# A change to a kernel

A Trainium2 kernel in raw Bass. Each change is traced through the code before it is run; then its result is given, and at the end why.

## The inputs

From the reference program:

~~~python
D_MODEL = 1024
BATCH = 1
SEQ = 512
DEPTH = 1
DEC_BATCH = 8
DEC_SEQ = 8
PAST_LEN = 2048
PAGE_SIZE = 128
R_HEAD_DIM = 64
R_HEADS = D_MODEL // (2 * R_HEAD_DIM)
R_WIDTH = R_HEADS * R_HEAD_DIM
DECAY_LORA = 64
AAA_LORA = 64
GATE_LORA = 128
LNX_EPS = 64e-5
F_HEAD_DIM = 64
F_HEADS = D_MODEL // (2 * F_HEAD_DIM)
F_WIDTH = F_HEADS * F_HEAD_DIM
Q_BLOCK = 128
N_EXPERTS = 64
TOP_K = 6
N_GROUPS = 8
TOPK_GROUPS = 4
EXPERT_FF = 256
SHARED_FF = 256
ROUTED_SCALE = 2.5
NORM_EPS = 1e-6
OFF_R = 0
OFF_K = OFF_R + R_WIDTH
OFF_V = OFF_K + R_WIDTH
OFF_WLO = OFF_V + R_WIDTH
OFF_ALO = OFF_WLO + DECAY_LORA
OFF_GLO = OFF_ALO + AAA_LORA
R_COLS = OFF_GLO + GATE_LORA
OFF_FQ = R_COLS
OFF_FK = OFF_FQ + F_WIDTH
OFF_FV = OFF_FK + F_WIDTH
OFF_FF = OFF_FV + F_WIDTH
OFF_GR = OFF_FF + F_HEADS
OFF_GF = OFF_GR + D_MODEL
IN_COLS = OFF_GF + D_MODEL
kernel_name = 'rwkv7_fox_moe_adaln_step'
F32 = jnp.float32
~~~

The reference program's inputs, by name, type and shape:

~~~text
x_prompt: float32 [1, 512, 1024]
x_sample: float32 [8, 8, 1024]
c_prompt: float32 [1, 1024]
c_sample: float32 [8, 1024]
cache_k: float32 [160, 128, 8, 64]
cache_v: float32 [160, 128, 8, 64]
cache_logf: float32 [160, 128, 8]
page_table: int32 [8, 16]
state_wkv: float32 [8, 8, 64, 64]
state_shift: float32 [8, 1024]
w_ada: float32 [1024, 6144]
b_ada: float32 [6144]
norm1_g: float32 [1024]
w_in: float32 [1024, 5384]
mu_shift: float32 [1792]
w0: float32 [512]
w_w2: float32 [64, 512]
a0: float32 [512]
w_a2: float32 [64, 512]
w_g2: float32 [128, 512]
k_k: float32 [512]
k_a: float32 [512]
r_k: float32 [8, 64]
lnx_w: float32 [512]
lnx_b: float32 [512]
b_f: float32 [8]
w_br_r: float32 [512, 1024]
w_br_f: float32 [512, 1024]
w_out: float32 [1024, 1024]
norm2_g: float32 [1024]
w_router: float32 [1024, 64]
e_bias: float32 [64]
w_exp_gate: float32 [64, 1024, 256]
w_exp_up: float32 [64, 1024, 256]
w_exp_down: float32 [64, 256, 1024]
w_sh_gate: float32 [1024, 256]
w_sh_up: float32 [1024, 256]
w_sh_down: float32 [256, 1024]
normf_g: float32 [1024]
~~~

## The kernel

This version passes the check below. Parts that the changes do not touch are left out, as marked.

~~~python
from contextlib import ExitStack
import numpy as np
import concourse.bass as bass
from concourse import mybir
ALU = mybir.AluOpType
ACT = mybir.ActivationFunctionType
AX = mybir.AxisListType
F32 = mybir.dt.float32
I32 = mybir.dt.int32
U32 = mybir.dt.uint32
D = 1024
DC = D // 128
# ... lines 13 to 16 left out
NT = NP_ + NSM
NTP = NP_ // 128
NTT = NTP + 1
# ... lines 20 to 31 left out
NE = 64
TOPK = 6
# ... lines 34 to 38 left out
NITER = NE // 2 + (NT * TOPK) // 128 + 3
# ... lines 40 to 50 left out
def tile_rows(i):
    return 128 if i < NTP else NSM
def build(nc, t, o):
    ctx = ExitStack()
    with ctx:
        ARENA = 53156
        arena = ctx.enter_context(nc.sbuf_tensor("arena", [128, ARENA], F32))
        psum = ctx.enter_context(nc.psum_tensor("psum", [128, 8, 512], F32))
        def view(off, *dims):
            n = int(np.prod(dims))
            assert off + n <= ARENA, (off, dims)
            a = arena[:, off:off + n]
            if len(dims) == 2:
                a = a.rearrange("p (a b) -> p a b", a=dims[0])
            elif len(dims) == 3:
                a = a.rearrange("p (a b c) -> p a b c", a=dims[0], b=dims[1])
            return a
        at = [0]
# ... lines 69 to 76 left out
        ident, ones = take(128), take(128)
        up_incl, up_strict, low_neg, blk64 = take(128), take(128), take(128), take(128)
        same = take(8, 128)
# ... lines 80 to 98 left out
        small_at = [at[0]]
        at[0] += 60
        CONST = at[0]
        def take_small(n):
            small_at[0] += n
            assert small_at[0] <= CONST
            return view(small_at[0] - n, n)
        hT = take(DC, NCOL)
        PM = take(RCH, NT)
# ... lines 108 to 114 stand in the diff
        table = view(end0, 132).bitcast(I32)[0:1]
        x_all = view(small0, NTT, D)
        bcast = view(small0 + NTT * D, 2, 2, D)
        PM0 = CONST + DC * NCOL
        part = [view(PM0 + 512 * k, 512) for k in range(2)]
        bada = view(PM0 + 1024, 2 * D)[0:1]
        gain1 = view(PM0 + 1024 + 2 * D, D)
        QKV0 = PM0 + RCH * NT
        cT = view(QKV0, NB + 1, DC)
# ... lines 124 to 127 left out
        slot2 = ring0 + 2 * DC * 512
# ... lines 129 to 135 left out
        Rb, Ub = view(ring0, H, HD), view(ring0 + 512, H, HD)
        Sst, S0 = view(ring0 + 1024, NPAIR, HD), view(ring0 + 1280, NPAIR, HD)
        TM = [[view(ring0 + 1536 + 384 * p, 3, 128) for p in range(NPAIR)],
              [view(PM0 + 12 * NT + 384 * p, 3, 128) for p in range(3)] + [view(small0 - 1024, 3, 128)]]
        AT0 = ring0 + 1536 + 1536
# ... lines 141 to 155 left out
        vpage = [view(ring0 + 2048 * k, 4, W) for k in range(5)]
        kpage = [view(PM0, 4, W), view(PM0 + 2048, 4, W), view(ring0 + 5 * 2048, 4, W)]
# ... lines 158 to 181 left out
        w_rt = view(small0 + 13312, DC, NE)
# ... lines 183 to 191 left out
        score, biased, masked = route(NTT, NE), route(NTT, NE), route(NTT, NE)
        top8, gtop, gscore, gmask, gpen = route(NTT, 8, 8), route(NTT, 8), route(NTT, 8), route(NTT, 8), route(NTT, 8)
        gidx_u, gidx = route(NTT * 8).bitcast(U32).rearrange("p (a b) -> p a b", a=NTT), route(NTT, 8)
        geq = route(NTT, 8, 4)
        etop, eidx_u, eidx = route(NTT, 8), route(NTT * 8).bitcast(U32).rearrange("p (a b) -> p a b", a=NTT), route(NTT, 8)
        onehot, prod = route(NTT, TOPK, NE), route(NTT, TOPK, NE)
        chosen, rank, over = route(NTT, NE), route(NTT, NE), route(NTT, NE)
        count, ntile, tile_end, tile_start, cmp_i = route(NE), route(NE), route(NE), route(NE), route(NE)
        wsum, valid, ebias = route(8), route(8), route(NE)
        posf = route(NTT, TOPK)
        item_f, item_i, n_i, iota_p = route(2), route(2).bitcast(I32), route(1).bitcast(I32), route(1)
        half_p = route(1)
        iota_r, row_of, item_of, payload = route(128), route(NTT * TOPK), route(NTT * TOPK), route(NTT * TOPK)
        slot_f = prod.rearrange("p i k e -> p (i k e)")[:, 0:4 * NITER].rearrange("p (a i) -> p a i", a=4)
        key, top_key = route(NE), route(8)
        wide, inv_width, width_rows = route(NE), route(NE), route(NE)
        sel2, nt2, end2, start2 = route(2, NE), route(2, NE), route(2, NE), route(2, NE)
# ... lines 209 to 214 stand in the diff
        slots3 = [s.rearrange("p (i k) -> p i k", k=2) for s in slots]
        g_idx, s_idx = [view(keep + 400 + 2 * k, 1).bitcast(I32) for k in range(2)], [view(keep + 404 + 2 * k, 1).bitcast(I32) for k in range(2)]
        itemD = scratch("itemD", (1, 136), I32)
        ykD = scratch("ykD", (NT * 8, D))
        hg = [view(small0, D), view(small0 + 3424, D)]
        hgT = [view(CONST + 2048 + 1024 * k, DC, 128) for k in range(2)]
        h2p = view(QKV0 + NTT * D, D)
        hgT_n = hgT[1].rearrange("p c s -> p (c s)")[:, 0:512].rearrange("p (c s) -> p c s", c=4)
        wgu = [view(ring0 + 6144 * k, 2, DC, EFF) for k in range(2)]
        wdn = [view(ring0 + 6144 * k + 4096, 2, D) for k in range(2)]
# ... lines 225 to 227 left out
        ykb = [view(off, TOPK, D) for off in (ring0, ring0 + 6144, CONST)]
# ... lines 229 to 235 left out
        blocks = [("ada", j) for j in range(4)] + [("in", j) for j in range(8)] + [("ada", j) for j in range(4, 12)] + [
            ("gate", OGR), ("gate", OGF), ("gate", OGR + 512), ("gate", OGF + 512), ("out", 0), ("out", 1), ("shared", 0), ("down", 0)]
# ... lines 238 to 255 left out
        c_landed, g_landed, x_landed, par_landed = sem("c_landed"), sem("g_landed"), sem("x_landed"), sem("par_landed")
# ... lines 257 to 265 left out
        v_ps, v_out, f_act, lf_done = sem("v_ps"), sem("v_out"), sem("f_act"), sem("lf_done")
# ... lines 267 to 269 left out
        order_dve, order_act, order_pool = sem("order_dve"), sem("order_act"), sem("order_pool")
# ... lines 271 to 296 left out
        lg_ps, chosen_done, slots_in, tables, slots_wide = sem("lg_ps"), sem("chosen_done"), sem("slots_in"), sem("tables"), sem("slots_wide")
        slot_set, items_stored, pool_route = sem("slot_set"), sem("items_stored"), sem("pool_route")
# ... lines 299 to 307 left out
        def n_items(eng):
            eng.wait_ge(items_stored, 32)
            return eng.value_load(itemD[0:1, 128:129], min_val=2 * ((NT * TOPK) // 128) - 4, max_val=2 * (NE // 2 + (NT * TOPK) // 128) - 4)
# ... lines 311 to 316 left out
        def halves(i):
            return [slice(0, 64), slice(64, 128)][0:tile_rows(i) // 64]
# ... lines 319 to 327 left out
        def _(sp):
# ... lines 329 to 335 left out
            def weights(n):
# ... lines 337 to 351 left out
                elif kind == "shared":
# ... lines 353 to 355 left out
                elif kind == "down":
                    slot, src = wdown, t['w_sh_down'].rearrange("(p c) n -> p c n", c=2)
# ... lines 358 to 360 left out
            load(bada, t['b_ada'].rearrange("(a n) -> a n", a=1)[:, 0:2 * D], g_landed)
            load(gain1, t['norm1_g'].rearrange("(a n) -> a n", a=1).broadcast_to([128, D]), g_landed)
# ... lines 363 to 380 left out
            for i in range(NTT):
                r = tile_rows(i)
# ... lines 383 to 458 left out
            load(gain2, t['norm2_g'].rearrange("(a n) -> a n", a=1).broadcast_to([128, D]), bc_landed)
            for k, j in enumerate((2, 3, 4)):
                load(bc2[:, k, 0, :], modD[0:1, j * D:j * D + D].broadcast_to([128, D]), bc_landed)
                for b in range(NB):
                    load(bc2[8 * b:8 * b + 8, k, 1, :],
                         modD[b + 1:b + 2, j * D:j * D + D].broadcast_to([8, D]), bc_landed)
            weights(25)
            weights(26)
            load(g2b[:, 0, :], modD[0:1, 5 * D:6 * D].broadcast_to([128, D]), x_landed)
            for b in range(NB):
                load(g2b[8 * b:8 * b + 8, 1, :], modD[b + 1:b + 2, 5 * D:6 * D].broadcast_to([8, D]), x_landed)
            load(nfb, t['normf_g'].rearrange("(a n) -> a n", a=1).broadcast_to([128, D]), x_landed)
            weights(27)
            for i in range(NTT):
                sp.wait_ge(h_ready, 5 + i + 1)
                store(h2D[128 * i:128 * i + tile_rows(i)], h2[0:tile_rows(i), i, :], mod_stored)
            load(ebias, t['e_bias'].rearrange("(a n) -> a n", a=1).broadcast_to([128, NE]), g_landed)
# ... lines 476 to 478 left out
            def expert(item):
                return sp.value_load(table[:, bass.ds(item, 1)], min_val=0, max_val=NE - 1)
# ... lines 481 to 483 left out
                         t[name][bass.ds(e, 1)].rearrange("e (p c) n -> p e (c n)", c=DC), gu_landed[u])
            def load_down(e, u):
                src = t['w_exp_down'][bass.ds(e, 1)]
                if u == 0:
                    load(wdn[0].rearrange("p c n -> p (c n)").unsqueeze(1), src.rearrange("e (p c) n -> p e (c n)", c=2), dn_landed[0])
                else:
                    load(wdn[1].unsqueeze(1), src.rearrange("e (c p) n -> p e c n", c=2), dn_landed[1])
            rest = n_items(sp)
            load(table[:, 0:128], itemD[0:1, 0:128], table_landed)
# ... lines 493 to 500 stand in the diff
                sp.wait_ge(sg_ps, 5 + i + 1)
                load_gate_up(e, 0)
                e1 = expert(i + 1)
                sp.wait_ge(sd_ps, 5 + i)
                load_down(e1, 1)
                e1 = expert(i + 3)
                sp.wait_ge(sg_ps, 5 + i + 2)
                load_gate_up(e1, 1)
                sp.wait_ge(sd_ps, 5 + i + 1)
                load_down(e, 0)
            e = expert(rest + 3)
            sp.wait_ge(sd_ps, 5 + rest + 2)
            load_down(e, 1)
# ... lines 514 to 516 left out
            for q, i in enumerate(yk_order):
                r = tile_rows(i)
                src = ykD.rearrange("(t k) d -> t k d", k=8)[128 * i:128 * i + r, 0:TOPK]
# ... lines 520 to 528 left out
            for q, i in enumerate(yk_order):
                sp.wait_ge(h_ready, 10 + q + 1)
                dst = o['y_prompt'][0, 128 * i:128 * i + 128] if i < NTP else o['y_sample'].rearrange("b t d -> (b t) d")
                store(dst, x1[0:tile_rows(i), i, :])
            sp.wait_ge(out_sem, 16 * 38)
        @block.gpsimd
        def _(pool):
# ... lines 536 to 543 left out
            def then(ins):
                n[0] += 1
                ins.then_inc(order_pool, 1)
                pool.wait_ge(order_pool, n[0])
# ... lines 548 to 551 left out
            then(pool.memset(ident, 0.0))
            pool.affine_select(out=ident, in_=ident, compare_op=ALU.not_equal, fill=1.0, base=0, pattern=[[-1, 128]],
# ... lines 554 to 573 left out
            for i in range(NTT):
                for m in range(min(levels(i), 6)):
                    for g in range(2):
# ... lines 577 to 584 left out
                        for sl in halves(i):
                            ins = pool.tensor_tensor(ML[g][sl], AT[i % 2][sl, 4 * g:4 * g + 4, sl],
                                                     level[sl, m, sl].unsqueeze(1).broadcast_to([64, 4, 64]), ALU.mult)
# ... lines 588 to 599 left out
                    page = pool.value_load(table[:, NPG * b + 4 * g + k:NPG * b + 4 * g + k + 1], min_val=0, max_val=159)
                    pool.dma_start(vpage[q % 5][:, k:k + 1, :], t['cache_v'].rearrange("n s h d -> n s (h d)")[bass.ds(page, 1)]
                                   .rearrange("n s c -> s n c")).then_inc(v_landed[q % 5], 16)
            pool.wait_ge(h_ready, 5 + NTT)
            then(pool.iota(iota_r, [[1, 128]], base=0, channel_multiplier=0, allow_small_or_imprecise_dtypes=True))
            then(pool.iota(iota_p, [[1, 1]], base=0, channel_multiplier=1, allow_small_or_imprecise_dtypes=True))
            then(pool.iota(payload.rearrange("p (i k) -> p i k", i=NTT), [[128 * 8, NTT], [1, TOPK]], base=1,
                           channel_multiplier=8, allow_small_or_imprecise_dtypes=True))
            then(pool.memset(half_p[0:64], 0.0))
# ... lines 609 to 615 stand in the diff
            pool.wait_ge(mod_stored, 16 * 8 + 16 * NTT)
            pool.wait_ge(slots_wide, 1)
            def gather(item, u, first=False):
                if not first:
                    pool.wait_ge(tr1, 22 + item - 1)
                pool.tensor_copy(g_idx[u], slots[u][:, bass.ds(item - u, 1)]).then_inc(idx_g, 1)
                pool.wait_ge(idx_g, item + 1)
                if u == 0:
                    pool.indirect_dma_start(hg[0], None, h2D, bass.IndirectOffsetOnAxis(g_idx[0], 0),
                                            bounds_check=item + (NT - 1), oob_is_err=False).then_inc(hg_landed[0], 16)
# ... lines 626 to 657 left out
        def _(act):
            n = [0]
            def then(ins):
                n[0] += 1
                ins.then_inc(order_act, 1)
                act.wait_ge(order_act, n[0])
# ... lines 664 to 672 left out
            for i in range(NTT):
                r = tile_rows(i)
# ... lines 675 to 677 left out
            for i in range(NTT + 1):
                T = tile_rows(i) if i < NTT else NB
# ... lines 680 to 706 left out
            act.activation(fT[0:H, NCOL // 2:], psum[0:H, 1, 0:NT - NCOL // 2], ACT.Identity, bias=bf_c[0:H, :]).then_inc(f_act, 1)
            act.wait_ge(f_act, 1)
            then(act.activation(fabs[0:H], fT[0:H], ACT.Abs))
            then(act.activation(fabs[0:H], fabs[0:H], ACT.Exp, scale=-1.0))
            act.activation(fabs[0:H], fabs[0:H], ACT.Ln, bias=1.0).then_inc(f_act, 1)
            act.wait_ge(mixed, RCH)
            done(act.activation(PM[0:64, 12, :], PM[0:64, 12, :], ACT.Tanh), lora_in)
            done(act.activation(PM[:, 13, :], PM[:, 13, :], ACT.Sigmoid), lora_in)
            for q in range(3 * NPAIR):
                act.wait_ge(lora_ps, q + 1)
                p, k = q // 3, q % 3
                for a, b, bank in ((0, NP_, 2 * (q % 3)), (NP_, NT, 2 * (q % 3) + 1)):
                    src = psum[:, bank, 0:b - a]
                    if k == 0:
                        ins = act.activation(LW[:, p, a:b], src, ACT.Sigmoid, bias=w0c[:, p:p + 1])
                    elif k == 1:
                        ins = act.activation(AA[:, p, a:b], src, ACT.Sigmoid, bias=a0c[:, p:p + 1])
# ... lines 724 to 777 left out
            def turned(i):
                T = tile_rows(i)
# ... lines 780 to 783 left out
            for i in range(NTT):
                T = tile_rows(i)
# ... lines 786 to 788 left out
                for m in range(1, levels(i)):
                    for g in range(2):
# ... lines 791 to 793 left out
                        sl = slice(64 if m == 6 else 0, T)
# ... lines 795 to 861 left out
            for b in range(NB + 1):
# ... lines 863 to 875 left out
                if b >= 1:
                    act.wait_ge(ot_ps, b)
                    for e in range(2):
                        sl, c0 = slice(64 * e, 64 * e + 64), NP_ + NS * (b - 1)
# ... lines 880 to 882 left out
            for m in range(DC):
                for k in range(2):
# ... lines 885 to 889 left out
                    act.activation(sg[k].rearrange("p (a s) -> p a s", a=2), psum[:, b0:b0 + 2, 0:NT // 2], ACT.Sigmoid).then_inc(mg_sg, 1)
            def turned_h2(i):
                T = tile_rows(i)
                for half in range(2):
                    act.wait_ge(tr1, 12 + 2 * i + half + 1)
                    src = psum[:, 4 + 2 * (i % 2) + half, 0:4 * T].rearrange("p (c s) -> p c s", c=4)
                    act.activation(hT[:, 4 * half:4 * half + 4, 128 * i:128 * i + T], src, ACT.Copy).then_inc(ev1, 1)
            for i in range(NTT):
                r = tile_rows(i)
                act.wait_ge(x1_done, NTT + i + 1)
                done(act.activation(h2[0:r, i, :], x1[0:r, i, :], ACT.Square, accum_out=ss[0:r, i:i + 1]), sq1)
                if i >= 1:
# ... lines 902 to 911 stand in the diff
                act.wait_ge(sg_ps, i + 1)
                if i >= 2:
                    act.wait_ge(sg_mul, i - 1)
                act.activation(sil_s[i % 2][0:T], psum[0:T, 4 + i % 2, 0:EFF], ACT.Silu).then_inc(sg_act, 1)
                act.wait_ge(sg_tr, i + 1)
                if i >= 2:
                    act.wait_ge(sd_ps, i - 1)
                act.activation(actT_s[i % 2][:, :, 0:T], psum[:, 6, 0:2 * T].rearrange("p (c s) -> p c s", c=2), ACT.Copy).then_inc(sg_at, 1)
                act.wait_ge(sd_ps, i + 1)
# ... lines 921 to 952 left out
            act.wait_ge(f_act, 2 + 2)
# ... lines 954 to 980 left out
            for q, i in enumerate(yk_order):
                for k in range(2 if q == 0 else 4):
                    ins = act.activation(mix[q][:, k, :], ident, ACT.Copy, scale=wsel[:, i, k:k + 1])
                ins.then_inc(mix_ready, 1)
            def squares(q, half):
                i = yk_order[q]
                r, c = tile_rows(i), slice(512 * half, 512 * half + 512)
                act.wait_ge(x1_done, 10 + 2 * q + half + 1)
                done(act.activation(junk3[0:r], x1[0:r, i, c], ACT.Square, scale=1.0 / 32, accum_out=sq_half[0:r, half, q:q + 1]), sq1)
            def root(q):
                r = tile_rows(yk_order[q])
# ... lines 992 to 1000 left out
        def _(dve):
            n = [0]
            def then(ins):
                n[0] += 1
                ins.then_inc(order_dve, 1)
                dve.wait_ge(order_dve, n[0])
# ... lines 1007 to 1017 left out
            then(dve.tensor_reduce(fold, ident.rearrange("p (g m) -> p m g", g=4), AX.X, ALU.add))
            then(dve.tensor_copy(fold_s.rearrange("p (b s) -> p b s", b=NB), fold[:, 1:NB + 1].unsqueeze(2).broadcast_to([128, NB, NS])))
# ... lines 1020 to 1050 left out
            then(dve.tensor_copy(head8[0:H], ident[0:H, 0:H].unsqueeze(2).broadcast_to([H, H, NS])))
            for a in (slice(0, 64), slice(64, 128)):
# ... lines 1053 to 1055 left out
            then(dve.tensor_reduce(eye64, ident.rearrange("p (e j) -> p j e", e=2), AX.X, ALU.add))
# ... lines 1057 to 1064 left out
            dve.wait_ge(g_landed, 32)
# ... lines 1066 to 1075 left out
            for i in range(NTT):
                r, kind = tile_rows(i), i // NTP
# ... lines 1078 to 1092 left out
            for i in range(NTT):
                dve.wait_ge(v_ps, i + 1)
                r = tile_rows(i)
                dve.tensor_copy(vtok[0:r, i, :], psum[0:r, 6 + i % 2, :]).then_inc(v_out, 1)
            dve.wait_ge(f_act, 2)
            dve.scalar_tensor_tensor(fT[0:H], fT[0:H], 0.0, fabs[0:H], ALU.min, ALU.subtract).then_inc(lf_done, 1)
            dve.wait_ge(lf_done, 1)
            dve.tensor_tensor_scan(cum[0:H, 0:NP_], ones[0:H, 0:1].broadcast_to([H, NP_]), fT[0:H, 0:NP_], 0.0, ALU.mult, ALU.add)
            then(dve.tensor_tensor_scan(cum[0:H, NP_:], segment[0:H, NP_:], fT[0:H, NP_:], 0.0, ALU.mult, ALU.add))
            done(dve.tensor_scalar(cum[0:H], cum[0:H], -1.0, None, ALU.mult), lf_done)
            for i in range(NTT):
                r = tile_rows(i)
# ... lines 1105 to 1107 left out
            for p in range(NPAIR):
# ... lines 1109 to 1113 left out
                then(dve.tensor_tensor(c3, c3, c_mid[:, p, :].unsqueeze(2).broadcast_to([128, NTP, 128]), ALU.subtract))
# ... lines 1115 to 1138 left out
            def masked_pairs(i, heads):
                T = tile_rows(i)
# ... lines 1141 to 1146 left out
            def level_added(i, m, g):
                T, heads = tile_rows(i), slice(4 * g, 4 * g + 4)
                if m == 0:
                    dve.wait_ge(p_ps, lv(i, 0, g))
                    idb = eye64[0:T].unsqueeze(1).broadcast_to([T, 4, 64])
# ... lines 1152 to 1171 left out
            def state_kept(i):
                dve.wait_ge(s_ps, i + 1)
                then(dve.tensor_tensor(Sst, S0, psum[:, 2, 0:256].rearrange("p (a t) -> p a t", a=NPAIR), ALU.add))
                done(dve.tensor_tensor(Sst, Sst, CC[:, :, 128 * i + 127:128 * i + 128].broadcast_to([128, NPAIR, HD]), ALU.mult), s_out)
            def state_scaled(i):
                if i == 0:
                    done(dve.memset(S0.rearrange("p a b -> p (a b)"), 0.0), s0_ready)
                else:
                    done(dve.tensor_tensor(S0, Sst, e_mid[:, :, i:i + 1].broadcast_to([128, NPAIR, HD]), ALU.mult), s0_ready)
# ... lines 1181 to 1209 left out
            own = same[0:NSM, 3, 0:NSM:NS].unsqueeze(2).broadcast_to([NSM, NB, HD])
            dve.wait_ge(u_out, NTP + 1)
            for h in range(H):
# ... lines 1213 to 1215 left out
                dve.tensor_tensor(xv.rearrange("s (b i) -> s b i", b=NB),
                                  TM[0][h // 2][0:NSM, 0, 64 * (h % 2):64 * (h % 2) + 64].unsqueeze(1).broadcast_to([NSM, NB, HD]), own, ALU.mult)
                done(dve.tensor_tensor(xu.rearrange("s (b i) -> s b i", b=NB),
                                       Ub[0:NSM, h].unsqueeze(1).broadcast_to([NSM, NB, HD]), own, ALU.mult), x_ready)
                if h % 2 == 1:
# ... lines 1221 to 1225 left out
                    done(dve.tensor_tensor(st3, st3, CC[:, p, NP_ + NS - 1:NT:NS].unsqueeze(2).broadcast_to([128, NB, HD]), ALU.mult), x_out)
# ... lines 1227 to 1252 left out
            def past_queries(p):
                if p == 0:
                    dve.wait_ge(ada_bc, 12)
                    then(dve.tensor_copy(head_rows[0:64], ident[0:64, 0:64].rearrange("p (b h) -> p b h", b=NB).unsqueeze(3)
                                         .broadcast_to([64, NB, H, NS])))
                    dve.wait_ge(out_sem, 16 * (1 + NPAIR * NB))
                then(dve.memset(qblk[p].rearrange("p b x -> p (b x)"), 0.0))
                for e in range(2):
                    sl = slice(64 * e, 64 * e + 64)
# ... lines 1262 to 1351 left out
            def added_out(q):
                i, half = q % NTT, q // NTT
                r, kind = tile_rows(i), i // NTP
                dve.wait_ge(xo_ps, q + 1)
                c = slice(512 * half, 512 * half + 512)
# ... lines 1357 to 1360 left out
            for i in range(NTT):
                added_out(NTT + i)
                r, kind = tile_rows(i), i // NTP
                dve.wait_ge(sq1, 5 + i + 1)
                dve.tensor_scalar(rstd[0:r, i:i + 1], ss[0:r, i:i + 1], 1.0 / D, EPS, ALU.mult, ALU.add).then_inc(ms1, 1)
                dve.wait_ge(sqrt1, 1 + i + 1)
                then(dve.reciprocal(rstd[0:r, i:i + 1], rstd[0:r, i:i + 1]))
                then(dve.scalar_tensor_tensor(h2p[0:r], x1[0:r, i, :], rstd[0:r, i:i + 1], bc2[0:r, 2, kind, :], ALU.mult, ALU.mult))
                done(dve.tensor_tensor(h2[0:r, i, :].rearrange("t (s p c) -> t p s c", s=2, c=4),
                                       h2p[0:r].rearrange("t (p s c) -> t p s c", s=2, c=4),
                                       bc2[0:r, 1, kind, :].rearrange("t (p s c) -> t p s c", s=2, c=4), ALU.add), h_ready)
            def shared_product(i):
                T = tile_rows(i)
                dve.wait_ge(sg_act, i + 1)
# ... lines 1375 to 1392 stand in the diff
            then(dve.tensor_reduce(gmask, geq, AX.X, ALU.add))
            then(dve.tensor_scalar(gpen, gmask, -1.0, BIG, ALU.add, ALU.mult))
            gm = [a.rearrange("p i g -> p (i g)").unsqueeze(2).broadcast_to([128, NTT * 8, 8]) for a in (gmask, gpen)]
            m3 = masked.rearrange("p i (g j) -> p (i g) j", g=8)
            then(dve.tensor_tensor(m3, biased.rearrange("p i (g j) -> p (i g) j", g=8), gm[0], ALU.mult))
            then(dve.tensor_tensor(m3, m3, gm[1], ALU.add))
            shared_product(0)
            for i in range(NTT):
                then(dve.max(etop[:, i, :], masked[:, i, :]))
                then(dve.max_index(eidx_u[:, i, :], etop[:, i, :], masked[:, i, :]))
            then(dve.tensor_copy(eidx, eidx_u))
            then(dve.tensor_tensor(onehot, iota64.unsqueeze(1).unsqueeze(1).broadcast_to([128, NTT, TOPK, NE]),
# ... lines 1405 to 1417 stand in the diff
            then(dve.scalar_tensor_tensor(key, count, float(NE), iota64, ALU.mult, ALU.subtract))
            then(dve.tensor_copy(cmp_i, key))
            for m in range(NE // 16):
                then(dve.max(top_key, cmp_i))
                if m < NE // 16 - 1:
                    then(dve.match_replace(cmp_i, top_key, cmp_i, -BIG))
            then(dve.tensor_scalar(sel2[:, 0, :], key, top_key[:, 7:8], None, ALU.is_ge))
            then(dve.tensor_scalar(sel2[:, 1, :], sel2[:, 0, :], -1.0, 1.0, ALU.mult, ALU.add))
            then(dve.tensor_scalar(inv_width, sel2[:, 1, :], 1.0 / 128, 1.0 / 128, ALU.mult, ALU.add))
# ... lines 1427 to 1431 left out
            then(dve.tensor_tensor(nt2, sel2, ntile.unsqueeze(1).broadcast_to([128, 2, NE]), ALU.mult))
            for k in range(2):
                ins = dve.tensor_tensor_scan(end2[:, k, :], ones[:, 0:NE], nt2[:, k, :], 0.0, ALU.mult, ALU.add)
# ... lines 1435 to 1438 left out
            then(dve.tensor_scalar(item_i, item_f, float(NE - 1), None, ALU.min))
            then(dve.tensor_tensor(item_f[:, 0:1], end2[:, 0, NE - 1:NE], end2[:, 1, NE - 1:NE], ALU.max))
            done(dve.tensor_scalar(n_i, item_f[:, 0:1], -2.0, 2.0, ALU.add, ALU.mult), tables)
            then(dve.tensor_tensor(start2, end2, nt2, ALU.subtract))
            shared_product(2)
            then(dve.tensor_scalar(start2[:, 1, :], start2[:, 1, :], float(NITER), None, ALU.add))
            then(dve.tensor_tensor(start2, start2, sel2, ALU.mult))
            then(dve.tensor_tensor(tile_start, start2[:, 0, :], start2[:, 1, :], ALU.add))
            then(dve.tensor_tensor(rank, rank, inv_width.unsqueeze(1).broadcast_to([128, NTT, NE]), ALU.mult))
# ... lines 1448 to 1451 left out
            then(dve.tensor_tensor(over, over, tile_start.unsqueeze(1).broadcast_to([128, NTT, NE]), ALU.add))
            then(dve.tensor_tensor(rank, rank, width_rows.unsqueeze(1).broadcast_to([128, NTT, NE]), ALU.mult))
            then(dve.tensor_tensor(rank, rank, over, ALU.add))
            then(dve.tensor_tensor(prod, onehot, rank.unsqueeze(2).broadcast_to([128, NTT, TOPK, NE]), ALU.mult))
            then(dve.tensor_reduce(posf, prod, AX.X, ALU.add))
            then(dve.tensor_scalar(valid, valid, -1.0, -float(NOWHERE), ALU.add, ALU.mult))
            then(dve.tensor_tensor(posf, posf, valid[:, 0:NTT].unsqueeze(2).broadcast_to([128, NTT, TOPK]), ALU.add))
            pos = posf.rearrange("p i k -> p (i k)")
            then(dve.tensor_scalar(row_of, pos, 1.0 / 256, -127.5 / 256, ALU.mult, ALU.add))
            then(dve.tensor_scalar(row_of, row_of, ROUND, None, ALU.add))
            then(dve.tensor_scalar(row_of, row_of, ROUND, None, ALU.subtract))
            then(dve.scalar_tensor_tensor(item_of, row_of, -256.0, pos, ALU.mult, ALU.add))
            for j in range(NTT * TOPK):
                if j >= 8:
                    dve.wait_ge(slot_set, j - 7)
                if j == 7:
                    shared_product(3)
# ... lines 1469 to 1475 stand in the diff
            for u in range(2):
                ins = dve.scalar_tensor_tensor(slot_f[:, u], found[u], -1.0, slot_f[:, u], ALU.add, ALU.add)
            then(ins)
            then(dve.tensor_scalar(slot_f[:, 2:4], slot_f[:, 0:2], 0.125, -0.4375, ALU.mult, ALU.add))
            then(dve.tensor_scalar(slot_f[:, 2:4], slot_f[:, 2:4], ROUND, None, ALU.add))
            then(dve.tensor_scalar(slot_f[:, 2:4], slot_f[:, 2:4], ROUND, None, ALU.subtract))
            for k in range(2):
                dve.tensor_copy(slots3[0][:, :, 1 - k], slot_f[:, 2 * k])
                ins = dve.scalar_tensor_tensor(slots3[1][:, :, 1 - k], slot_f[:, 2 * k + 1], 2.0, half_p.broadcast_to([128, NITER]), ALU.mult, ALU.add)
            ins.then_inc(slots_wide, 1)
            shared_product(4)
# ... lines 1487 to 1530 left out
            for i in yk_order:
                r, kind = tile_rows(i), i // NTP
                then(dve.tensor_tensor(h2[0:r, i, :], h2[0:r, i, :], g2b[0:r, kind, :], ALU.mult))
                then(dve.tensor_tensor(x1[0:r, i, :], x1[0:r, i, :], h2[0:r, i, :], ALU.add))
            def weighted(q, half):
                i = yk_order[q]
                r, kind, c = tile_rows(i), i // NTP, slice(512 * half, 512 * half + 512)
# ... lines 1538 to 1541 left out
                if q == 0:
                    then(dve.tensor_scalar(acc, y[0:r, 2, c], wsel[0:r, i, 2:3], None, ALU.mult))
                    for k in range(3, TOPK):
# ... lines 1545 to 1553 left out
            def normed(q):
                i = yk_order[q]
                r = tile_rows(i)
# ... lines 1557 to 1568 left out
        def _(pe):
            def landed(n):
                pe.wait_ge(w_landed[slot_of[n]], landed_at[n])
                return wring[slot_of[n]] if n < 27 else wdown
# ... lines 1573 to 1579 left out
            def ada_wide(j):
# ... lines 1581 to 1584 left out
                pe.matmul(psum[:, b0, :], fold[:, 0:1].broadcast_to([128, 128]), part[j % 2], start=True, stop=True)
# ... lines 1586 to 1597 left out
            pe.wait_ge(g_landed, 32)
# ... lines 1599 to 1606 left out
            for i in range(NTT + 1):
                T = tile_rows(i) if i < NTT else NB
# ... lines 1609 to 1612 left out
                for c in range(DC):
                    src = x_all[0:T, i, c::DC] if i < NTT else sstate[:, c::DC]
                    ins = pe.transpose(psum[:, 2 + 2 * (i % 2) + c // 4, T * (c % 4):T * (c % 4) + T], src, ident[0:T, 0:T])
# ... lines 1616 to 1635 left out
            for i in range(NTT):
                r = tile_rows(i)
# ... lines 1638 to 1646 left out
            for i in range(NTT):
                r = tile_rows(i)
                if i >= 2:
                    pe.wait_ge(lf_out, i - 1)
                for p in range(NPAIR):
                    pe.transpose(psum[0:r, 2 + i % 2, 128 * p:128 * p + 128], kT[:, p, 128 * i:128 * i + r], ident)
                pe.transpose(psum[0:r, 4 + i % 2, 0:H], fT[0:H, 128 * i:128 * i + r], ident[0:H, 0:H]).then_inc(kt_ps, 1)
# ... lines 1654 to 1656 left out
            pe.wait_ge(f_act, 1)
# ... lines 1658 to 1699 left out
            def turned(i, pairs):
                T = tile_rows(i)
                cols = slice(128 * i, 128 * i + T)
# ... lines 1703 to 1705 left out
                for p in pairs:
                    if p >= 2:
                        pe.wait_ge(tm_out, 4 * i + p - 1)
                    for k, src in enumerate((vT, khat, AA)):
                        ins = pe.transpose(psum[0:T, 2 + p % 2, 128 * k:128 * k + 128], src[:, p, cols], ident)
                    ins.then_inc(tm_ps, 1)
            def pairwise(i, heads):
                T = tile_rows(i)
                cols = slice(128 * i, 128 * i + T)
                for p in range(heads[0] // 2, heads[-1] // 2 + 1):
# ... lines 1716 to 1721 left out
                    for k, (a, b) in enumerate(((AA, KK), (AA, rho), (khat, KK), (khat, rho))):
                        for e, sl in enumerate((slice(0, 64), slice(64, 128))):
# ... lines 1724 to 1727 left out
            def level_products(i, m, g):
# ... lines 1729 to 1731 left out
                for k in range(4):
                    c = slice(64 * k, 64 * k + 64)
# ... lines 1734 to 1737 left out
                    for sl in halves(i):
                        ins = pe.matmul(psum[sl, 4 + g, c], ML[g][sl, k, :], TI[sl, 4 * g + k, 0, :] if m else ident[sl, sl],
# ... lines 1740 to 1756 left out
            def carried(i):
                cols = slice(128 * i, 128 * i + 128)
# ... lines 1759 to 1761 left out
                for p in range(NPAIR):
                    dst = [psum[:, 2 + e, 64 * p:64 * p + 64] for e in range(2)]
                    for e, sl in enumerate((slice(0, 64), slice(64, 128))):
                        pe.matmul(dst[e], KK[sl, p, cols], S0[sl, p, :], start=True, stop=False)
                    for e, sl in enumerate((slice(0, 64), slice(64, 128))):
# ... lines 1767 to 1774 left out
            def outputs_of(i):
                cols = slice(128 * i, 128 * i + 128)
                pe.wait_ge(u_out, i + 1)
                for p in range(NPAIR):
                    halves_ = [(2 * p + e, slice(64 * e, 64 * e + 64)) for e in range(2)]
# ... lines 1780 to 1787 left out
            def state_of(i):
                for p in range(NPAIR):
                    halves_ = [(2 * p + e, slice(64 * e, 64 * e + 64)) for e in range(2)]
# ... lines 1791 to 1833 left out
            for p in range(NPAIR):
                if p >= 2:
                    pe.wait_ge(st_out, p - 1)
                for b in range(NB):
                    ins = pe.transpose(psum[:, p % 2, 64 * b:64 * b + 64], state_rows(p, b), ident[0:HD, 0:HD])
                ins.then_inc(st_ps, 1)
            pe.wait_ge(st_out, NPAIR)
            for p in range(NPAIR):
                for b in range(NB):
                    for e in range(2):
                        sl, c0 = slice(64 * e, 64 * e + 64), NP_ + NS * b
# ... lines 1845 to 1850 left out
            for p in range(NPAIR):
                ins = pe.transpose(psum[0:N, 4, 128 * p:128 * p + 128], ro_sb[:, 0, 64 * p:64 * p + 64], ident)
            ins.then_inc(ro_ps, 1)
            for h in range(H):
                p, sl = h // 2, slice(64 * (h % 2), 64 * (h % 2) + 64)
# ... lines 1856 to 1862 left out
            for h in range(H):
                p, sl = h // 2, slice(64 * (h % 2), 64 * (h % 2) + 64)
# ... lines 1865 to 1868 left out
            for h in range(H):
                p, sl = h // 2, slice(64 * (h % 2), 64 * (h % 2) + 64)
# ... lines 1871 to 1878 left out
            for q in range(1 + 2 * NPAIR):
# ... lines 1880 to 1883 left out
                for k in range(4):
# ... lines 1885 to 1887 left out
                    ins = pe.transpose(psum[0:HD, 6 + q % 2, 128 * k:128 * k + 128], src, ident)
# ... lines 1889 to 1905 left out
            def scores(j):
                qt, h = j // H, j % H
                p, sl, kw = h // 2, slice(64 * (h % 2), 64 * (h % 2) + 64), 128 * (qt + 1)
# ... lines 1909 to 1912 left out
                pe.matmul(dst[:, 0:kw], ident[:, h:h + 1].broadcast_to([128, 128]), cum[:, 0:kw], start=False, stop=False)
                pe.matmul(dst[:, kw - 128:kw], ident, low_neg, start=False, stop=True).then_inc(at_sc, 1)
            def outputs(j):
                qt, h = j // H, j % H
                p, sl = h // 2, slice(64 * (h % 2), 64 * (h % 2) + 64)
# ... lines 1918 to 1926 left out
            for j in range(NTP * H):
# ... lines 1928 to 1932 left out
                for k in range(j // H + 1):
                    ins = pe.transpose(psum[:, 3 + j % 2, 128 * k:128 * k + 128], Pb[j % 3][:, 128 * k:128 * k + 128], ident)
# ... lines 1935 to 1945 left out
            def turn_keys(j):
# ... lines 1947 to 1951 left out
                for k in range(4):
                    ins = pe.transpose(psum[:, j % 2, 128 * k:128 * k + 128], kpage[q % 3][:, k, 128 * p:128 * p + 128], ident)
                ins.then_inc(kt_tr, 1)
            rows = [slice(32 * p, 32 * p + 32) for p in range(NPAIR)]
            used = [slice(32 * p, 32 * p + 16) for p in range(NPAIR)]
            def group(q):
# ... lines 1958 to 1965 left out
                for p in range(NPAIR):
                    pe.matmul(psum[rows[p], 2 + q % 2, :], qblk[p][:, b, :], KTb[(4 * q + p) % 6], start=True, stop=False)
# ... lines 1968 to 1974 left out
            def new_scores(b):
                if b >= 1:
                    pe.wait_ge(nw_out, b)
                for p in range(NPAIR):
                    pe.matmul(psum[rows[p], 4, 0:64], qblk[p][:, b, :], kT[:, p, NP_:], start=True, stop=False)
# ... lines 1980 to 1983 left out
            def turn_probs(a, m):
# ... lines 1985 to 1988 left out
                if m < 4:
                    for k in range(4):
                        c0 = 128 * (4 * m + k)
                        ins = pe.transpose(psum[:, 5 + n % 2, 128 * k:128 * k + 128], Ssb[a % 2][:, c0:c0 + 128], ident)
                else:
                    ins = pe.transpose(psum[0:64, 5 + n % 2, 0:128], Ssb[a % 2][:, PAST:], ident)
                ins.then_inc(at_tp, 1)
            def page_values(a, g):
# ... lines 1997 to 1999 left out
                for k in range(4):
                    for p in range(NPAIR):
                        ins = pe.matmul(psum[rows[p], 7, 0:128], PTs[a % 2][:, 4 * g + k, rows[p]], vpage[q % 5][:, k, 128 * p:128 * p + 128],
                                        start=(g + k == 0), stop=False)
                ins.then_inc(vq_mm, 1)
            def sample_values(a):
# ... lines 2006 to 2010 left out
                for p in range(NPAIR):
                    ins = pe.matmul(psum[rows[p], 7, 0:128], PTs[a % 2][0:64, 16, rows[p]], vtok[0:64, NTP, 128 * p:128 * p + 128],
                                    start=False, stop=True)
                ins.then_inc(at_o, 1)
            def turn_output(b):
# ... lines 2016 to 2018 left out
                pe.transpose(psum[:, 7, 128:256], Osb, ident).then_inc(ot_ps, 1)
# ... lines 2020 to 2039 left out
            for m in range(DC):
                wr, wf = landed(20 + 2 * (m // 4)), landed(21 + 2 * (m // 4))
                c = slice(128 * (m % 4), 128 * (m % 4) + 128)
                for k, (w, col, src, n) in enumerate(((wr, c, hT, DC), (w_brr, slice(128 * m, 128 * m + 128), YT, NPAIR),
                                                      (wf, c, hT, DC), (w_brf, slice(128 * m, 128 * m + 128), yfT, NPAIR))):
# ... lines 2045 to 2058 left out
            def project_out(q):
                i, w = q % NTT, landed(24 + q // NTT)
                r = tile_rows(i)
# ... lines 2062 to 2065 left out
                ins.then_inc(xo_ps, 1)
            def turn_h2(i):
                T = tile_rows(i)
                pe.wait_ge(h_ready, 5 + i + 1)
                if i >= 2:
                    pe.wait_ge(ev1, 12 + 2 * (i - 1))
                for c in range(DC):
                    ins = pe.transpose(psum[:, 4 + 2 * (i % 2) + c // 4, T * (c % 4):T * (c % 4) + T], h2[0:T, i, 512 * (c // 4) + c % 4:512 * (c // 4) + 512:4], ident[0:T, 0:T])
                    if c % 4 == 3:
                        ins.then_inc(tr1, 1)
# ... lines 2076 to 2081 stand in the diff
                ins.then_inc(lg_ps, 1)
            for q in range(NTT):
                project_out(q)
            for i in range(NTT):
                project_out(NTT + i)
                if i >= 2:
                    router(i - 2)
                if i >= 1:
                    turn_h2(i - 1)
            router(NTT - 2)
# ... lines 2092 to 2099 stand in the diff
                for k in range(2):
                    for c in range(DC):
# ... lines 2102 to 2107 stand in the diff
                for c in range(2):
# ... lines 2109 to 2114 stand in the diff
                    for c in range(2):
                        ins = pe.matmul(psum[0:T, half + 2 * (i % 2), :], actT_s[i % 2][:, c, 0:T],
                                        wd[:, D * c + 512 * half:D * c + 512 * half + 512], start=(c == 0), stop=(c == 1))
                ins.then_inc(sd_ps, 1)
            def ranks():
                pe.wait_ge(chosen_done, 1)
                for i in range(NTT):
                    dst = psum[:, 7, NE * i:NE * i + NE]
                    for j in range(i):
                        pe.matmul(dst, ones, chosen[:, j, :], start=(j == 0), stop=False)
                    ins = pe.matmul(dst, up_strict, chosen[:, i, :], start=(i == 0), stop=True)
                ins.then_inc(rk_ps, 1)
                for i in range(NTT):
                    ins = pe.matmul(psum[:, 7, NTT * NE:NTT * NE + NE], ones, chosen[:, i, :], start=(i == 0), stop=(i == NTT - 1))
                ins.then_inc(rk_ps, 1)
            def slot_table():
# ... lines 2131 to 2148 stand in the diff
                if not first:
                    pe.wait_ge(ev1, 22 + item)
                    pe.wait_ge(hx_v, item)
                if u == 0:
                    for c in range(DC):
                        ins = pe.transpose(psum[:, c // 4, 128 * (c % 4):128 * (c % 4) + 128], hg[0][:, 512 * (c // 4) + c % 4:512 * (c // 4) + 512:4], ident)
                else:
                    for c in range(4):
                        ins = pe.transpose(psum[:, c // 2, 128 * (c % 2):128 * (c % 2) + 128], hg[1][:, c:512:4], ident)
# ... lines 2158 to 2176 left out
            def turn_act(item, u, first=False):
# ... lines 2178 to 2180 left out
                if u == 0:
                    for c in range(2):
                        ins = pe.transpose(psum[:, 4, 128 * c:128 * c + 128], acte[0][:, c::2], ident)
                else:
                    ins = pe.transpose(psum[:, 4, 0:128], acte[1][:, 0:128], ident)
# ... lines 2186 to 2223 left out
            for q, i in enumerate(yk_order):
                r = tile_rows(i)
# ... lines 2226 to 2242 left out
    arrays, ins, outs = {}, {}, {}
# ... lines 2244 to 2246 left out
        ins[name] = nc.dram_tensor(f"in_{name}", a.shape, _mybir.dt.from_np(a.dtype), kind="ExternalInput").ap()
# ... lines 2248 to 2252 left out
~~~

## The check

Each version is built for the chip and then run in the instruction-level simulator with its race detector on. The run must end, and the outputs must be finite and agree with the reference within bounds. A version can fail by a data race, a semaphore race, a deadlock, NaN or inf, wrong values, a read of memory that it has not written, or a refusal by the build. The simulator fills memory that was never written with NaN and refuses most reads of bytes that still belong to an earlier tile. The race detector takes semaphore waits and drains, with what follows from them, as order. Queue order serves between TensorE's matmuls and transposes, except in the row-tile case below; on another engine it does not order a compute instruction's write after an earlier compute instruction's read, whatever the distance. It also counts as data races, when nothing orders them, two engines on one PSUM bank and 32-partition quadrant, reads included; two matmuls from different row tiles of one tiling mode into one bank and quadrant; and two Pool instructions in which different Q7 cores both read or both write the same 16 partitions, the cores being counted from each operand's start partition. A wait on an engine's compute instruction covers its earlier compute instructions. Most reads of SBUF or PSUM bytes last written under another tensor's name are refused, padding included.

## Change 1, to the kernel above

~~~diff
--- before.py
+++ after.py
@@ -108,7 +108,7 @@
         qT, kT, vtok = take(NPAIR, NT), take(NPAIR, NT), take(NTT, W)
         ring0 = at[0]
         wring = [take(DC, 512) for _ in range(3)]
-        wdown = view(ring0 + 5632, 2, D)
+        wdown = view(ring0 + 6144, 2, D)
         small0 = at[0]
         KK, AA, LW, CC, GG, BV = [take(NPAIR, NT) for _ in range(6)]
         end0 = at[0]
@@ -209,6 +209,7 @@
         keep = small0 + 3000
         wsel = view(keep, NTT, TOPK)
         iota64 = iota_r[:, 0:NE]
+        low_slots = masked[0:64, 0, 0:NITER]
         row_hot = [view(QKV0 + NTT * D + 256 * k, 128) for k in range(8)]
         item_hot = [view(QKV0 + NTT * D + 256 * k + 128, 2 * NITER) for k in range(8)]
         slots = [view(keep + 120 + 2 * NITER * k, 2 * NITER).bitcast(I32) for k in range(2)]
@@ -493,8 +494,8 @@
             sp.wait_ge(table_landed, 32)
             e = expert(0)
             load_gate_up(e, 0)
+            load_down(e, 0)
             sp.wait_ge(sd_ps, NTT)
-            load_down(e, 0)
             load_gate_up(expert(1), 1)
             with sp.Fori(0, rest + 2, 2) as i:
                 e = expert(i + 2)
@@ -609,7 +610,8 @@
             then(pool.memset(half_p[64:128], 1.0))
             then(pool.memset(valid, 1.0))
             then(pool.memset(valid[64:128, NTP:NTP + 1], 0.0))
-            pool.memset(score.rearrange("p a b -> p (a b)"), 0.5).then_inc(pool_route, 1)
+            pool.memset(score[64:128, NTP, :], 0.5).then_inc(pool_route, 1)
+            pool.wait_ge(pool_route, 1)
             then(pool.memset(hg[0], 0.0))
             then(pool.memset(hg[1], 0.0))
             rest = n_items(pool)
@@ -902,10 +904,10 @@
                     turned_h2(i - 1)
                 act.wait_ge(ms1, 1 + i + 1)
                 act.activation(rstd[0:r, i:i + 1], rstd[0:r, i:i + 1], ACT.Sqrt).then_inc(sqrt1, 1)
+            act.wait_ge(lg_ps, NTP)
+            act.activation(score[:, 0:NTP, :], psum[:, 3, 0:NTP * NE].rearrange("p (i e) -> p i e", i=NTP), ACT.Sigmoid).then_inc(f_act, 1)
             turned_h2(NTT - 1)
-            act.wait_ge(pool_route, 1)
             act.wait_ge(lg_ps, NTT)
-            act.activation(score[:, 0:NTP, :], psum[:, 3, 0:NTP * NE].rearrange("p (i e) -> p i e", i=NTP), ACT.Sigmoid).then_inc(f_act, 1)
             act.activation(score[0:NSM, NTP, :], psum[0:NSM, 3, NTP * NE:NTT * NE], ACT.Sigmoid).then_inc(f_act, 1)
             for i in range(NTT):
                 T = tile_rows(i)
@@ -1375,18 +1377,23 @@
                 if i >= 2:
                     dve.wait_ge(sg_tr, i - 1)
                 dve.tensor_tensor(act_s[i % 2][0:T], sil_s[i % 2][0:T], psum[0:T, 4 + i % 2, EFF:2 * EFF], ALU.mult).then_inc(sg_mul, 1)
+            def group_order(tiles):
+                s = slice(tiles[0], tiles[-1] + 1)
+                then(dve.tensor_tensor(biased[:, s], score[:, s], ebias.unsqueeze(1).broadcast_to([128, len(tiles), NE]), ALU.add))
+                for i in tiles:
+                    for g in range(8):
+                        ins = dve.max(top8[:, i, g, :], biased[:, i, 8 * g:8 * g + 8])
+                then(ins)
+                then(dve.tensor_tensor(gscore[:, s], top8[:, s, :, 0], top8[:, s, :, 1], ALU.add))
+                for i in tiles:
+                    then(dve.max(gtop[:, i, :], gscore[:, i, :]))
+                    then(dve.max_index(gidx_u[:, i, :], gtop[:, i, :], gscore[:, i, :]))
+            dve.wait_ge(f_act, 2 + 1)
+            dve.wait_ge(g_landed, 48)
+            group_order(range(NTP))
             dve.wait_ge(f_act, 2 + 2)
-            dve.wait_ge(g_landed, 48)
-            eb = ebias.unsqueeze(1).broadcast_to([128, NTT, NE])
-            then(dve.tensor_tensor(biased, score, eb, ALU.add))
-            for i in range(NTT):
-                for g in range(8):
-                    ins = dve.max(top8[:, i, g, :], biased[:, i, 8 * g:8 * g + 8])
-            then(ins)
-            then(dve.tensor_tensor(gscore, top8[:, :, :, 0], top8[:, :, :, 1], ALU.add))
-            for i in range(NTT):
-                then(dve.max(gtop[:, i, :], gscore[:, i, :]))
-                then(dve.max_index(gidx_u[:, i, :], gtop[:, i, :], gscore[:, i, :]))
+            dve.wait_ge(pool_route, 1)
+            group_order(range(NTP, NTT))
             then(dve.tensor_copy(gidx, gidx_u))
             then(dve.tensor_tensor(geq, iota64[:, 0:8].unsqueeze(1).unsqueeze(3).broadcast_to([128, NTT, 8, 4]),
                                    gidx[:, :, 0:4].unsqueeze(2).broadcast_to([128, NTT, 8, 4]), ALU.is_equal))
@@ -1405,13 +1412,13 @@
                                    eidx[:, :, 0:TOPK].unsqueeze(3).broadcast_to([128, NTT, TOPK, NE]), ALU.is_equal))
             then(dve.tensor_reduce(chosen, onehot.rearrange("p i k e -> p i e k"), AX.X, ALU.add))
             done(dve.tensor_tensor(chosen, chosen, valid[:, 0:NTT].unsqueeze(2).broadcast_to([128, NTT, NE]), ALU.mult), chosen_done)
+            shared_product(1)
             then(dve.tensor_tensor(prod, onehot, score.unsqueeze(2).broadcast_to([128, NTT, TOPK, NE]), ALU.mult))
             then(dve.tensor_reduce(wsel, prod, AX.X, ALU.add))
             then(dve.tensor_reduce(wsum[:, 0:NTT], wsel, AX.X, ALU.add))
             then(dve.reciprocal(wsum[:, 0:NTT], wsum[:, 0:NTT]))
             then(dve.tensor_scalar(wsum[:, 0:NTT], wsum[:, 0:NTT], ROUTED_SCALE, None, ALU.mult))
             then(dve.tensor_tensor(wsel, wsel, wsum[:, 0:NTT].unsqueeze(2).broadcast_to([128, NTT, TOPK]), ALU.mult))
-            shared_product(1)
             dve.wait_ge(rk_ps, 4 + 2)
             then(dve.tensor_copy(count, psum[:, 7, NTT * NE:NTT * NE + NE]))
             then(dve.tensor_copy(rank, psum[:, 7, 0:NTT * NE].rearrange("p (i e) -> p i e", i=NTT)))
@@ -1469,7 +1476,9 @@
                 dve.tensor_scalar(row_hot[j % 8], iota_r, row_of[:, j:j + 1], payload[:, j:j + 1], ALU.is_equal, ALU.mult)
                 dve.tensor_scalar(item_hot[j % 8], iota_r[:, 0:2 * NITER], item_of[:, j:j + 1], None, ALU.is_equal).then_inc(slots_in, 1)
             dve.wait_ge(slot_set, NTT * TOPK)
-            found = (psum[:, 7, 384:384 + NITER], psum[:, 5, 0:NITER])
+            dve.tensor_copy(low_slots, psum[0:64, 7, 384 + NITER:384 + 2 * NITER]).then_inc(slots_in, 1)
+            dve.wait_ge(slot_set, NTT * TOPK + 1)
+            found = (psum[:, 7, 384:384 + NITER], psum[:, 7, 0:NITER])
             for u in range(2):
                 ins = dve.tensor_scalar(slot_f[:, u], found[u], 0.0, float(NOWHERE), ALU.is_equal, ALU.mult)
             then(ins)
@@ -2076,6 +2085,8 @@
             def router(i):
                 T = tile_rows(i)
                 pe.wait_ge(ev1, 12 + 2 * i + 2)
+                if i == NTP:
+                    pe.wait_ge(f_act, 2 + 1)
                 for c in range(DC):
                     ins = pe.matmul(psum[0:T, 3, NE * i:NE * i + NE], hT[:, c, 128 * i:128 * i + T], w_rt[:, c, :],
                                     start=(c == 0), stop=(c == DC - 1))
@@ -2092,8 +2103,7 @@
             turn_h2(NTT - 1)
             router(NTT - 1)
             w, wd = landed(26).rearrange("p c n -> p (c n)"), landed(27).rearrange("p c n -> p (c n)")
-            pe.wait_ge(f_act, 2 + 2)
-            def shared(i):
+            def shared_in(i):
                 T = tile_rows(i)
                 if i >= 2:
                     pe.wait_ge(sg_mul, i - 1)
@@ -2102,6 +2112,8 @@
                         ins = pe.matmul(psum[0:T, 4 + i % 2, EFF * k:EFF * k + EFF], hT[:, c, 128 * i:128 * i + T],
                                         w[:, 2048 * k + EFF * c:2048 * k + EFF * c + EFF], start=(c == 0), stop=(c == DC - 1))
                 ins.then_inc(sg_ps, 1)
+            def shared_out(i):
+                T = tile_rows(i)
                 pe.wait_ge(sg_mul, i + 1)
                 if i >= 1:
                     pe.wait_ge(sg_at, i)
@@ -2109,6 +2121,8 @@
                     ins = pe.transpose(psum[:, 6, T * c:T * c + T], act_s[i % 2][0:T, c::2], ident[0:T, 0:T])
                 ins.then_inc(sg_tr, 1)
                 pe.wait_ge(sg_at, i + 1)
+                if i == 1:
+                    pe.wait_ge(f_act, 2 + 2)
                 if i >= 2:
                     pe.wait_ge(sd_out, i - 1)
                 for half in range(2):
@@ -2131,18 +2145,23 @@
                 for j in range(NTT * TOPK):
                     pe.wait_ge(slots_in, j + 1)
                     rows, items, start, stop = row_hot[j % 8], item_hot[j % 8], j == 0, j == NTT * TOPK - 1
-                    pe.matmul(psum[:, 7, 384:384 + NITER], rows, items[:, 0:NITER], start=start, stop=stop)
-                    for k in range(2):
-                        ins = pe.matmul(psum[64 * k:64 * k + 64, 5, 0:NITER], rows[:, 0:64], items[:, NITER:],
-                                        start=start, stop=stop)
-                    ins.then_inc(slot_set, 1)
-            shared(0)
-            shared(1)
+                    pe.matmul(psum[:, 7, 384:384 + 2 * NITER], rows, items, start=start, stop=stop).then_inc(slot_set, 1)
+                pe.wait_ge(slots_in, NTT * TOPK + 1)
+                for k in range(2):
+                    ins = pe.matmul(psum[64 * k:64 * k + 64, 7, 0:NITER], ident[0:64, 0:64], low_slots, start=True, stop=True)
+                ins.then_inc(slot_set, 1)
+            shared_in(0)
+            shared_in(1)
             ranks()
-            shared(2)
-            shared(3)
+            shared_out(0)
+            shared_out(1)
+            shared_in(2)
+            shared_out(2)
+            shared_in(3)
             slot_table()
-            shared(4)
+            shared_out(3)
+            shared_in(4)
+            shared_out(4)
             pe.wait_ge(sd_out, NTT)
             def turn_rows(item, u, landed, first=False):
                 pe.wait_ge(hg_landed[u], landed)
~~~

### Trace

Step 1. Hunks in order, with NT = 576, NTP = 4, NTT = 5, NITER = 32 + 27 + 3 = 62.
- `wdown` moves from ring0+5632 to ring0+6144, 2048 words.
- `low_slots` names `masked[0:64, 0, 0:62]`.
- SP: the first `load_down(e, 0)` goes ahead of `sd_ps >= 5`.
- Pool: the memset shrinks to `score[64:128, 4, :]`, with a wait on `pool_route`.
- ACT: the four-tile Sigmoid follows `lg_ps >= 4`, and the `pool_route` wait goes.
- DVE: `group_order` splits the group ranking into tiles 0..3 and tile 4.
- DVE: `shared_product(1)` goes ahead of the `wsel` work.
- DVE: a copy from bank 7 to `low_slots`, and `found[1]` in bank 7.
- PE: `router(4)` waits for `f_act >= 3`.
- PE: `shared` splits into `shared_in` and `shared_out`, with `f_act >= 4` only at i = 1.
- PE: one 124-column slot matmul per j, two replicating matmuls, and a new order.

Step 2. Ring layout. The slots cover 0..4096, 4096..8192 and 8192..12288 words. `wdn[0]` is 4096..6144, `wgu[1]` is 6144..10240. The new `wdown` is 6144..8192, adjacent to `wdn[0]` and not overlapping it. Can the early load overwrite the weights of block 25? SP first passes `n_items`, which needs `items_stored >= 32`. That follows the whole slot computation on DVE, which follows every `added_out`. Block 26 cannot lie in slot 0, since `load_gate_up(e, 0)` already precedes the `sd_ps` wait; `slot2` points at 8192. `load_gate_up(expert(1), 1)`, which does cover `wdown`, remains behind `sd_ps >= 5`. The views of `sil_s`, `act_s` and `actT_s` and the wait inside `weights(27)` are left out, so nothing is concluded from them.

Step 3. Who fills `score`? ACT writes all 128 partitions of tiles 0..3 and partitions 0..63 of tile 4; Pool writes 64..127 of tile 4. The three pieces are disjoint and cover everything. DVE waits `f_act >= 3` before tiles 0..3, then `f_act >= 4` and `pool_route >= 1` before tile 4. `ebias` is covered by `g_landed >= 48`, ahead of the first half. The Pool memset starts at partition 64 while the `hg` memset starts at 0, so the cores differ; the new `pool.wait_ge(pool_route, 1)` separates them.

Step 4. Router and ACT cycle. PE runs project_out(9), router(2), turn_h2(3), router(3), turn_h2(4), router(4). router(3) needs `ev1 >= 20`, which `turned_h2(3)` in ACT's loop gives. ACT then sees `lg_ps` = 4, reads bank 3 and raises `f_act` to 3. turn_h2(4) needs `h_ready >= 10`, and DVE reaches it after ACT's last Sqrt. ACT's `turned_h2(4)` gives `ev1` = 22. router(4) waits for 22 and for `f_act >= 3`, so it cannot write bank 3 during the first Sigmoid. The second Sigmoid waits `lg_ps >= 5`. No cycle.

Step 5. Does the earlier Sigmoid write bytes still in use? `pool_route` formerly implied `h_ready >= 10`. Now `lg_ps >= 4` implies only `h_ready >= 9`, through turn_h2(3). ACT has also passed `ms1 >= 6`. DVE may still be reading `x1`, `rstd` and `bc2[0:64, :, 1, :]`, and writing `h2p` and `h2` for tile 4. `h2p` lies at QKV0+5120. The `route` base and the address of `bc2` are left out. If `score` tiles 0..3 lay on the kind-1 half of `bc2`, this would race; the printed lines show no such overlap. This remains open rather than a finding.

Step 6. Removed `f_act >= 4` before all shared work. shared_in(0) and (1) write banks 4 and 5. turn_h2(4) used those, and router(4) waited for `ev1 >= 22`, so the evacuation is finished. shared_out(0) writes banks 0 and 1; the `project_out` reads are covered by `h_ready >= 10`. shared_out(1) writes banks 2 and 3, the latter holding logits, after `f_act >= 4`. Bank 6 from turn_h2(3) was evacuated by `ev1` = 20, as was bank 7 before `ranks`.

Step 7. Deadlock trace. shared_in(0) gives `sg_ps` 1, ACT gives `sg_act` 1, and DVE multiplies tile 0 and later posts `chosen_done`. PE had only shared_in(1) before `ranks`, so it proceeds. DVE's `shared_product(1)` needs `sg_act` 2. ACT needs `sg_tr` 1 and `sd_ps` 1 first, and shared_out(0) supplies both with `sg_mul` 1. After that tile 1 completes. shared_in(2) needs `sg_mul` 1. DVE passes `rk_ps >= 6`, since `ranks` came earlier, and supplies `sg_mul` 3.
shared_in(3) needs `sg_mul` 2 and precedes the slot table, so at j = 7 DVE's `shared_product(3)` gets `sg_act` 4; ACT needed only `sd_ps` 3 for tile 2. The slot loop runs to 30. shared_out(3) then finds `sg_mul` 4, shared_in(4) follows, and DVE reaches `shared_product(4)` after `slot_set` 31. PE has passed that point, so the chain ends.

Step 8. Slot PSUM columns. Ranks take 0..320, counts 320..384, and slots 384..508, inside the 512-word bank. The j = 0 start clears bits but not data, and DVE read rank and count before raising `slots_in`. All 30 matmuls use one group over the same columns. `slots_in` reaches 30, `slot_set` 30, then DVE copies 64 x 62 values and raises `slots_in` to 31.
PE waits for 31 before writing columns 0..62, and DVE waits for `slot_set` 31 before reading them. The first start in each half clears bits only; by the Trainium skill's page "PSUM — Partial Sum Buffer" data in unwritten columns stays, so 384..446 survives for `found[0]`. The two outputs use different quadrants and K = 64 from partition 0, hence one row tile.

Step 9. Is the result the same? The old bank 5 was rows 0..63 by the second 62 items, repeated in both halves. The copy and identity products give exactly that; the other terms are zeros. `masked` was last read by `max_index`, each under `then`, so overwriting it is ordered. The DVE copy reads one PSUM input and writes SBUF in fp32, which is legal; the matmul operands both start at SBUF partition 0.

Step 10. Bank 5 now holds shared_in(3) results during the slot loop. Would slot products spoil them? The new code writes only bank 7, and `found` reads no bank 5. DVE's bank 7 reads after `slot_set` 31 meet PE work in banks 2, 3, 4 and 6 only.

Step 11. `group_order` repeats the old operations per tile. Each `then(ins)` after the max loop covers the earlier ones, and gidx is copied after both calls. Moving `shared_product(1)` touches neither `prod` nor `wsel`, and `wsel` is completed on DVE before the slots.

Step 12. No printed line yields a fault. The riskiest new access is ACT's earlier write of `score`, whose slot history is left out; its PSUM side is closed by `pe.wait_ge(f_act, 2 + 1)`. The next riskiest, the reuse of bank 7, is closed by `pe.wait_ge(slots_in, NTT * TOPK + 1)`. The version is expected to pass, with a data race as the main alternative.

Verdict before the run: it passes the check (chance of passing: 73 in 100).

### Result

The version passed the check. It also gave the right result on a Trainium2 chip.

## Why change 1 passed

A near version failed with a data race:

~~~text
RaceCondition: Serialization hazard (Pool instruction with Q7 core 0 writing SBUF partitions 64-79 then Pool instruction with Q7 core 4 writing SBUF partitions 64-79): the earlier instruction is Pool instruction #284 and engine Pool is only synchronized with Pool instructions through #283 when the current instruction issues; two Q7 cores both reading, or both writing, the same 16 SBUF partitions at the same time can corrupt data and hang the Pool engine (seen on trn2 hardware). Make the Pool engine wait for the earlier instruction's completion before it issues the current one.
Earlier instruction:
[cut]
~~~

From that version to this one:

~~~diff
--- before.py
+++ after.py
@@ -612,4 +612,5 @@
             then(pool.memset(valid[64:128, NTP:NTP + 1], 0.0))
             pool.memset(score[64:128, NTP, :], 0.5).then_inc(pool_route, 1)
+            pool.wait_ge(pool_route, 1)
             then(pool.memset(hg[0], 0.0))
             then(pool.memset(hg[1], 0.0))
~~~

The Trainium skill's GPSIMD page says consecutive Pool instructions are no barrier between Q7 cores. The message adds that two cores writing the same 16 partitions at once can corrupt data and hang the engine. In a Pool compute instruction the cores are counted from the operand's start partition.

The new `pool.memset(score[64:128, NTP, :], 0.5)` starts at partition 64, so core 0 writes 64-79. The next instruction, `then(pool.memset(hg[0], 0.0))`, starts at 0, so core 4 writes 64-79. The bytes differ; the shared partitions are the hazard. The memset increments `pool_route`, not `order_pool`, so no `then` waits for it before `hg[0]`'s memset is issued. Only the added `pool.wait_ge(pool_route, 1)` does.

The near version lacks exactly that line. Its message fits: core 0, then core 4, both on 64-79, with Pool synchronized only through #283 and #284 unwaited. The cut message names no tensors, but the one differing line waits for the `score` memset just before the `hg[0]` memset, and with it the version passes, so these two memsets are the pair.

Before the change, the memset covered all of `score` from partition 0, so it and `hg[0]` gave each core the same partitions, and no wait was needed. The earlier `valid[64:128, NTP:NTP + 1]` memset also starts at 64, but its `then` waits for it.

The trace in hindsight. The forecast was right, and step 3 decided it: it saw starts 64 and 0 and closed the pair with the added wait. Step 12 ranked the `score` and bank 7 accesses as riskiest and did not name this pair, where the near version broke.

No printed line refutes a step. Step 2's "follows the whole slot computation on DVE" is an unsupported guess: the `items_stored` increments are left out, and `n_i` is signalled on `tables` before the slot loop, so the store likely comes earlier.

Step 5 rested on left-out `route` and `bc2` addresses; the pass settles that doubt for the race detector. Step 6 used `project_out` banks that are not printed.

To carry over. When a Pool compute instruction's start partition changes, compare its core-to-partition map with the neighbouring Pool instructions. Where different cores write the same 16 partitions, check for a wait on the earlier one's completion, even if the bytes are disjoint.
